# A change to a kernel

A Trainium2 kernel in raw Bass. Each change is traced through the code before it is run; then its result is given, and at the end why.

## The inputs

From the reference program:

~~~python
D_MODEL = 1024
BATCH = 1
SEQ = 256
DEPTH = 4
N_MIXERS = 3
N_MEM = 256
GRID_W = 64
HEAD_DIM = 64
ROPE_THETA = 10000.0
LN_EPS = 1e-5
RMS_EPS = 1e-6
MASK_VALUE = -1e30
FNET_GROUPS = 4
GQA_Q_HEADS = D_MODEL // HEAD_DIM
GQA_KV_HEADS = GQA_Q_HEADS // 4
Q_BLOCK = 128
DIL_PAIRS = ((128, 1), (512, 4), (2048, 16))
DIL_GROUPS = len(DIL_PAIRS)
DIL_HEADS = D_MODEL // HEAD_DIM
DIL_WIDTH = DIL_GROUPS * DIL_HEADS * HEAD_DIM
MEM_HEADS = 4
MEM_WIDTH = MEM_HEADS * HEAD_DIM
BRANCH_WIDTH = D_MODEL
INNER = BRANCH_WIDTH + MEM_WIDTH
TAIL = INNER + MEM_WIDTH
COLS_A = TAIL
COLS_B = GQA_Q_HEADS * HEAD_DIM + 2 * GQA_KV_HEADS * HEAD_DIM + TAIL
COLS_C = 3 * DIL_WIDTH + TAIL
N_LAYERS_A = (DEPTH + 2) // 3
N_LAYERS_B = (DEPTH + 1) // 3
N_LAYERS_C = DEPTH // 3
DEEPNORM_ALPHA = (2.0 * DEPTH) ** 0.25
DEEPNORM_BETA = (8.0 * DEPTH) ** -0.25
DEPTH_2 = 2
CHUNK = 128
D_MIX = D_MODEL
GMLP_HEADS = 4
GMLP_HEAD_DIM = 64
GMLP_W = GMLP_HEADS * GMLP_HEAD_DIM
SSD_HEADS = 6
def setup_inputs(seed=0):
    out = dict(first_inputs(seed))
    for name, value in second_inputs(seed + 1).items():
        if name != "x":
            out[name + "_2"] = value
    return out
def setup_inputs(seed=0):
    import zlib
    import numpy as np
    out = dict(_drawn_inputs(seed))
    spreads = {}
    factors = {'mem': 2.999,
     'w_mem_kv': 2.778,
     'q_norm_g': 8.0,
     'k_norm_g': 8.0,
     'gmlp_v_norm_g_2': 21.351,
     'gmlp_b_s_2': 8.0,
     'ssd_conv_b_2': 2.865,
     'ssd_norm_g_2': 4.023,
     'mla_q_norm_g_2': 8.0,
     'mla_kv_norm_g_2': 8.0,
     'final_norm_g_2': 22.465,
     'norm_mlp_g_2': 2.864}
    for name, (base, spread) in spreads.items():
        noise = np.random.default_rng([zlib.crc32(name.encode()), seed]).standard_normal(out[name].shape)
        drawn = base * np.exp(spread * noise) if base else spread * noise
        out[name] = __import__('jax').numpy.asarray(drawn.astype(out[name].dtype))
    for name, factor in factors.items():
        out[name] = (out[name] * factor).astype(out[name].dtype)
    return out
~~~

## The kernel

This version passes the check below. Parts that the changes do not touch are left out, as marked.

~~~python
from contextlib import ExitStack
import numpy as np
import concourse.bass as bass
from concourse import mybir
F32 = mybir.dt.float32
F32R = mybir.dt.float32r
I32 = mybir.dt.int32
ACT = mybir.ActivationFunctionType
ALU = mybir.AluOpType
AX = mybir.AxisListType
P = 128
S = 256
NB = S // P
D = 1024
KT = D // P
DH = 64
# ... lines 17 to 22 left out
YT = INNER // P
# ... lines 24 to 46 left out
RAW_SLOTS = 3
SPLIT_SLOTS = 3
UNIT = 2048
# ... lines 50 to 53 left out
def constants():
# ... lines 55 to 77 left out
    rc, rs = rope(t // 64, DH // 2)
# ... lines 79 to 100 left out
def build(nc, A, out):
    _, n_kept = constants()
    with ExitStack() as ctx:
        def sb(name, shape, dt=F32):
            return ctx.enter_context(nc.sbuf_tensor(name, shape, dt))
        w_raw = sb("w_raw", [P, RAW_SLOTS, UNIT])
        w_hi = sb("w_hi", [P, SPLIT_SLOTS, UNIT], F32R)
        w_lo = sb("w_lo", [P, SPLIT_SLOTS, UNIT], F32R)
# ... lines 109 to 116 left out
        gate = sb("gate", [P, YT, S])
# ... lines 118 to 141 left out
            def at(self, key):
                return self.order.setdefault(key, len(self.order) + 1)
            def after(self, key):
                return self.sem, self.at(key)
            def next(self, key):
                self.made += 1
                assert self.at(key) == self.made, (key, self.at(key), self.made)
                self.unit[key] = len(units) - 1
                return 1
        every = []
        product_done = Steps("product_done")
# ... lines 153 to 158 left out
        w_rounded = Steps("w_rounded")
        w_split = Steps("w_split")
# ... lines 161 to 197 left out
        w_loaded = [ctx.enter_context(nc.semaphore(f"w_loaded{i}")) for i in range(RAW_SLOTS)]
# ... lines 199 to 207 left out
        units = []
# ... lines 209 to 278 left out
        for nm, n in (("mix", 8), ("mlp", 8), ("conv_w", 20), ("conv_b", 5), ("cq", 3), ("ckv", 2), ("ssd", 3), ("bs", 4)):
# ... lines 280 to 313 left out
        def _(pe):
            def unit(source):
                u = len(units)
                units.append(source)
                pe.wait_ge(w_split.sem, w_split.at(u))
# ... lines 319 to 330 left out
            def feature_major(key, b, source, act, reader=act_read, hidden=None):
# ... lines 332 to 336 left out
                _, kts, n = source
# ... lines 338 to 348 left out
            def token_major(keys, banks, sources, act, reader=act_read, hidden=None, opened=True, closed=True):
# ... lines 350 to 355 left out
                for s, source in enumerate(sources):
                    u, w = unit(source)
                    _, kts, n = source
                    step = kts if hidden is None else 2
                    for k2, b in [(k2, b) for k2 in range(0, kts, step) for b in range(NB)]:
# ... lines 361 to 370 left out
                        elif b == NB - 1:
                            i.then_inc(product_done.sem, product_done.next(("unit", u)))
# ... lines 373 to 382 left out
            def hidden_from_rows(L, b0):
                for b in range(NB):
                    for j in range(4):
# ... lines 386 to 389 left out
                            left[b0 + j] = tiles_read.after((L, "zt", j))
# ... lines 391 to 397 left out
                        if b == NB - 1:
                            i.then_inc(product_done.sem, product_done.next((L, "zt", j)))
            def stream_tiles(L, added, n):
                for j in (2 * n, 2 * n + 1):
                    if 4 + j in left:
                        pe.wait_ge(*left[4 + j])
                    left[4 + j] = tiles_read.after((L, "zt", j))
# ... lines 405 to 409 left out
                    i.then_inc(product_done.sem, product_done.next((L, "zt", j)))
# ... lines 411 to 440 left out
            def memory_heads(L, qT_, steps):
# ... lines 442 to 444 left out
                pe.wait_ge(act_read.sem, act_read.at((L, "qm")))
# ... lines 446 to 455 left out
            def out_product(L, i):
                for n in range(2):
# ... lines 458 to 467 left out
                    for k0, kts in ((8, 2), (0, 4), (4, 4)):
                        u, w = unit(rows_of(A["w_out"][i], k0 * P, kts, n * 512, 512))
                        for b in range(NB):
# ... lines 471 to 474 left out
                            if k0 == 4:
                                m.then_inc(product_done.sem, product_done.next((L, "wo", n, b)))
                            elif b == NB - 1:
                                m.then_inc(product_done.sem, product_done.next(("unit", u)))
# ... lines 479 to 488 left out
            for j in range(4):
                pe.wait_ge(r_ready.sem, r_ready.at(("mem", "t", j)))
# ... lines 491 to 500 left out
            i.then_inc(product_done.sem, product_done.next(("mem", "v")))
            unit_done[u] = ("mem", "v")
            for li, (kind, j) in enumerate(LAYERS):
# ... lines 504 to 511 left out
                if kind == "a":
# ... lines 513 to 517 left out
                    for g in range(4):
                        for b in range(NB):
# ... lines 520 to 526 left out
                            i.then_inc(product_done.sem, product_done.next((L, "f1", g, b)))
# ... lines 528 to 530 left out
                    for t in range(4):
                        pe.wait_ge(act_read.sem, act_read.at((L, "f1", t, 0)))
                        pe.wait_ge(dve_read.sem, dve_read.at((L, "f1", t, 1)))
# ... lines 534 to 545 left out
                elif kind == "b":
# ... lines 547 to 568 left out
                    pe.wait_ge(act_read.sem, act_read.at((L, "qm")))
# ... lines 570 to 587 left out
                else:
                    w = A["w_in_c"][0]
                    gates(L, w, 3 * DIL_W, hidden=L, qT_=c_qmT)
                    chunks = [(s, g) for g in range(3) for s in range(2)] + [(2, g) for g in range(3)]
# ... lines 592 to 642 left out
                    for half in range(2):
# ... lines 644 to 647 left out
                        for g in range(3):
                            for s in range(2):
                                for t in range(2):
                                    pe.wait_ge(act_read.sem, act_read.at((L, half, "xt", s, g, t)))
# ... lines 652 to 659 left out
            for j in range(4):
                pe.wait_ge(tiles_read.sem, tiles_read.at((L, "zt", j)))
                n = j // 2
                for b in range(NB):
# ... lines 664 to 673 left out
                    elif b == NB - 1:
                        i.then_inc(product_done.sem, product_done.next(("xt", j)))
            for l in range(2):
# ... lines 677 to 681 left out
                def proj(nm, banks, c0, n, hidden=None):
                    token_major([(L, nm, b) for b in range(NB)], banks, [rows_of(w, kh * 512, 4, c0, n) for kh in range(2)], hT, hidden=hidden)
                proj("cq", CQ_BANK, C_DT, DTQ, hidden=(L, "mix"))
                proj("ck", CK_BANK, C_CKV, KVR)
                for u, n in enumerate((256, 256, 128)):
                    feature_major((L, "xbc", u), XBC_BANK[u], rows_of(w, 0, KT, C_XBC + u * 256, n), hT, reader=xbc_scaled)
                    if u == 0:
# ... lines 689 to 692 left out
                        left[RMS_BANK] = act_read.after((L, "rms"))
                        for b in range(NB):
                            i = nc.tensor.matmul(bank[RMS_BANK][:, b * P:(b + 1) * P], S_(8 + b, 1).to_broadcast([P, P]), ident, start=True, stop=True)
                        i.then_inc(product_done.sem, product_done.next((L, "rms")))
                tiles = [(cqt, SSD_H + k * P, "cq") for k in range(3)] + [(ckt, k * P, "ck") for k in range(2)]
                for t in range(3):
                    for nm in ("cq", "ck"):
                        for b in range(NB):
                            pe.wait_ge(latent_normal.sem, latent_normal.at((L, nm, b)))
                    transposes((L, "lt", t), LATENT_BANK[t],
                               [a[:, b, at:at + P] for a, at, _ in tiles[2 * t:2 * t + 2] for b in range(NB)], r_ready)
                proj("uv", [2, 3], C_UV, UV)
                pe.wait_ge(ws_loaded, 16 * (l + 1))
                transposes((L, "wst"), 4, [ws_raw[:, h, :] for h in range(4)], dve_read)
                u, wq = unit(rows_of(A["mla_w_qb_2"][l], 0, 3, 0, 576))
# ... lines 708 to 724 left out
                left[1] = dve_read.after((L, "cum"))
                o = bank[1]
                nc.tensor.matmul(o[:, 0:12], K("upto"), dtA, start=True, stop=True)
                nc.tensor.matmul(o[:, 12:24], K("ones"), dtA, start=True, stop=True).then_inc(product_done.sem, product_done.next((L, "cum")))
                for c in range(NB):
                    for g in range(2):
# ... lines 731 to 733 left out
                        left[n_b] = dve_read.after((L, "rc", c, g))
# ... lines 735 to 739 left out
                        i.then_inc(product_done.sem, product_done.next((L, "rc", c, g)))
                pe.wait_ge(gmlp_ready.sem, gmlp_ready.at((L, "v")))
                pe.wait_ge(dve_read.sem, dve_read.at((L, "wst")))
                if 1 in left:
                    pe.wait_ge(*left[1])
                left[1] = gating_read.after((L, "gm"))
# ... lines 746 to 749 left out
                i.then_inc(product_done.sem, product_done.next((L, "gm")))
# ... lines 751 to 755 left out
                for g in range(2):
                    if g == 1:
                        pe.wait_ge(product_done.sem, product_done.at((L, "cb", 0)))
# ... lines 759 to 762 left out
                    i.then_inc(product_done.sem, product_done.next((L, "cb", g)))
# ... lines 764 to 773 left out
                u, wkv = unit(rows_of(A["mla_w_kvb_2"][l], 0, 2, 0, 768))
                pe.wait_ge(r_ready.sem, r_ready.at((L, "lt", 2)))
                for n in range(2):
                    for b in range(NB):
# ... lines 778 to 780 left out
                        left[n_b] = act_read.after((L, "kv", n, b))
# ... lines 782 to 784 left out
                        i.then_inc(product_done.sem, product_done.next((L, "kv", n, b)))
                unit_done[u] = (L, "kv", 1, 1)
                for c in range(NB):
# ... lines 788 to 792 left out
                    left[n_b] = state_read.after((L, "yd", c))
# ... lines 794 to 796 left out
                    i.then_inc(product_done.sem, product_done.next((L, "yd", c)))
                pe.wait_ge(act_read.sem, act_read.at((L, "st")))
                for g in range(2):
                    left[1] = state_read.after((L, "yo", g))
                    if g == 1:
                        pe.wait_ge(product_done.sem, product_done.at((L, "yo", 0)))
                    i = nc.tensor.matmul(bank[1][:, 192 * g:192 * g + 192], xbcT[64 * g:64 * g + 64, 4, 3 + P:3 + S],
                                         st_sb[64 * g:64 * g + 64, :], start=True, stop=True)
                    i.then_inc(product_done.sem, product_done.next((L, "yo", g)))
# ... lines 806 to 812 left out
                pe.wait_ge(gating_read.sem, gating_read.at((L, "gm")))
# ... lines 814 to 852 left out
                for n in range(2):
                    for kh in range(2):
                        token_major([(L, "wo", n, b) for b in range(NB)], [2 * n, 2 * n + 1],
                                    [rows_of(A["w_out_2"][l], kh * 512, 4, n * 512, 512)],
                                    lambda k, b: rT(4 * kh + k, b), reader=dve_read, opened=kh == 0, closed=kh == 1)
                        if (n, kh) == (1, 0):
                            stream_tiles((L, "mlp"), (L, "wo"), 0)
                stream_tiles((L, "mlp"), (L, "wo"), 1)
                def up(e):
                    for u in range(2):
                        feature_major((L, "up", e, u), (2 * e + u) % 4,
                                      rows_of(A["mlp_w1_2"][l], 0, KT, (2 * e + u) * 256, 256), hT,
                                      hidden=(L, "mlp") if e + u == 0 else None)
                def down(e):
                    for u in range(2):
                        pe.wait_ge(r_ready.sem, r_ready.at((L, "up", e, u)))
# ... lines 869 to 872 left out
                    down_done[L, e] = unit_done[len(units) - 1]
                for e in range(9):
                    if e < 8:
                        up(e)
                    if e > 0:
                        down(e - 1)
        N_UNITS = len(units)
        @block.sync
        def _(sp):
            def load_unit(u):
                source, kts, n = units[u]
                sp.dma_start(w_raw[:, u % RAW_SLOTS, 0:kts * n].rearrange("p (k n) -> p k n", k=kts), source)\
                    .then_inc(w_loaded[u % RAW_SLOTS], 16)
            sp.dma_start(const[:, 0:P], A["const"][:, 0:P]).then_inc(ident_loaded, 16)
            load_unit(0)
            sp.dma_start(mem_in, A["mem"][0].rearrange("(b p) d -> p b d", p=P)).then_inc(mem_loaded, 16)
# ... lines 889 to 898 left out
            for nm in ("norm_mix_g_2", "norm_mlp_g_2", "ssd_conv_w_2", "ssd_conv_b_2", "mla_q_norm_g_2", "mla_kv_norm_g_2",
                       "ssd_norm_g_2", "gmlp_b_s_2"):
                a = A[nm]
# ... lines 902 to 906 left out
            for nm in ("q_norm_g", "k_norm_g", "gmlp_v_norm_g_2", "ssd_dt_bias_2", "ssd_a_log_2", "ssd_d_2"):
                flat = A[nm].rearrange("l n -> (l n)")
# ... lines 909 to 911 left out
            for u in range(RAW_SLOTS, N_UNITS):
                sp.wait_ge(w_split.sem, w_split.at(u - RAW_SLOTS))
                load_unit(u)
                for l, key in enumerate((("c0", "wo", 1, 1), ("d0", "wst"))):
                    if u == product_done.unit[key] + RAW_SLOTS + 1:
# ... lines 917 to 925 left out
        def _(pool):
            at = 0
            for a in (A["ln_in_g"], A["ln_in_b"], A["ln_g"], A["ln_b"]):
                flat = a if len(a.shape) == 1 else a.rearrange("l n -> (l n)")
# ... lines 930 to 940 stand in the diff
                _, kts, n = units[u]
                act.wait_ge(w_loaded[u % RAW_SLOTS], 16 * (u // RAW_SLOTS + 1))
                if u >= SPLIT_SLOTS:
                    act.wait_ge(product_done.sem, product_done.at(unit_done[u - SPLIT_SLOTS]))
                nc.scalar.activation(w_hi[:, u % SPLIT_SLOTS, 0:kts * n], w_raw[:, u % RAW_SLOTS, 0:kts * n], ACT.Copy).then_inc(w_rounded.sem, w_rounded.next(u))
            def round_weights(key, ahead=SPLIT_SLOTS):
                for u in range(w_rounded.made, min(N_UNITS, product_done.unit[key] + 1 + ahead)):
# ... lines 948 to 980 left out
            def gates(L, dst):
                evac((L, "qm"), flat2(dst), bank[0][:, :], scale=0.125)
                for u in range(5):
                    evac((L, "gate", u), flat2(gate[:, 2 * u:2 * u + 2, :]), bank[GATE_BANK[u]][:, :], ACT.Silu)
            def gates_and_memory(L, dst):
                evac((L, "qm"), flat2(dst), bank[0][:, :], scale=0.125)
                for u in range(4):
                    evac((L, "gate", u), flat2(gate[:, 2 * u:2 * u + 2, :]), bank[GATE_BANK[u]][:, :])
                    attend((L, "m"), MEMORY_STEPS[u])
                act.wait_ge(act_read.sem, act_read.at((L, "gate", 3)))
                nc.scalar.activation(flat2(gate[:, 0:8, :]), flat2(gate[:, 0:8, :]), ACT.Silu).then_inc(gate_ready.sem, gate_ready.next(L))
                evac((L, "gate", 4), flat2(gate[:, 8:10, :]), bank[GATE_BANK[4]][:, :], ACT.Silu)
                attend((L, "m"), MEMORY_STEPS[4])
            def hidden_hi(L, nxt, tiles, tiles_there):
                for j in range(4):
                    act.wait_ge(tiles_there.sem, tiles_there.at((L, "zt", j)))
# ... lines 997 to 999 left out
            for j in range(4):
                act.wait_ge(product_done.sem, product_done.at(("mem", "t", j)))
                nc.scalar.activation(flat2(r_hi[:, 2 * j:2 * j + 2, :]), bank[4 + j][:, :], ACT.Copy).then_inc(split_hi.sem, split_hi.next(("mem", j)))
# ... lines 1003 to 1009 left out
            hidden_hi("in", "a0", split_t, tiles_read)
# ... lines 1011 to 1014 left out
            evac(("mem", "k"), flat2(mkT[:, :, :]), bank[4][:, :])
            evac(("mem", "v"), flat2(mv[:, :, :]), bank[5][:, :])
            for li, (kind, j) in enumerate(LAYERS):
# ... lines 1018 to 1020 left out
                if kind == "a":
                    gates_and_memory(L, qmT)
                    for g in range(4):
                        evac((L, "f1", g, 0), spectra[:, 0, g, :], bank[2 * (g % 3)][:, :])
# ... lines 1025 to 1036 left out
                else:
                    gates_and_memory(L, c_qmT)
                    chunks = [(s, g) for g in range(3) for s in range(2)] + [(2, g) for g in range(3)]
# ... lines 1040 to 1054 left out
                    for half in range(2):
                        for n, (s, g) in enumerate(chunks):
# ... lines 1057 to 1061 left out
                            if 1 <= n <= 6:
                                s, g = chunks[n - 1]
                                for t in range(2):
                                    evac((L, half, "xt", s, g, t), flat2((cqT if s == 0 else ckT)[:, g, 2 * t:2 * t + 2, :]),
                                         bank[4 + t][:, :], scale=0.125 if s == 0 else 1.0)
                        dilated_heads(half, order[HEADS_BEFORE:])
                round_weights((L, "wo", 1, 0), SPLIT_SLOTS - 1)
# ... lines 1069 to 1076 left out
                round_weights((L, "wo", 1, 1))
            def row_squares(squares, a, total, key):
                if square_sum.made:
                    act.wait_ge(square_sum.sem, square_sum.made)
# ... lines 1081 to 1084 left out
            for l in range(2):
# ... lines 1086 to 1094 left out
                else:
                    round_weights(("d0", "dn", 1, 0), SPLIT_SLOTS - 1)
# ... lines 1097 to 1107 left out
                evac((L, "rms"), masked[:, 0, 0:S], bank[RMS_BANK][:, 0:S])
                for nm, a, c0, n, s0 in (("cq", cqt, SSD_H, Q_RANK, 0), ("ck", ckt, 0, KV_RANK, 2)):
                    for b in range(NB):
                        act.wait_ge(act_read.sem, act_read.at((L, nm, b)))
                        row_squares(split_t[:, 1, 0:n], a[:, b, c0:c0 + n], S_(44 + s0 + b, 1), (L, nm, b))
# ... lines 1113 to 1138 left out
                for c in range(NB):
                    for g in range(2):
                        round_weights((L, "rc", c, g))
                        act.wait_ge(dve_read.sem, dve_read.at((L, "rc", c, g)))
# ... lines 1143 to 1147 left out
                for n in range(2):
                    for b in range(NB):
                        evac((L, "kv", n, b), kvtok[:, b, n * 384:(n + 1) * 384], bank[KV_BANK[2 * n + b]][:, 0:384])
# ... lines 1151 to 1154 left out
                act.wait_ge(product_done.sem, product_done.at((L, "at")))
                nc.scalar.activation(flat2(r_hi[:, 0:2, :]), bank[GATING_BANK][:, :], ACT.Copy).then_inc(split_hi.sem, split_hi.next((L, "at")))
# ... lines 1157 to 1159 left out
                for what, h in attention_order(M_H, LONG, "tsv"):
                    if what == "s":
# ... lines 1162 to 1165 left out
                        for b, (c0, c1) in enumerate(((0, P), (P, P + S))):
# ... lines 1167 to 1189 left out
                round_weights((L, "wo", 1, 0), SPLIT_SLOTS - 1)
                hidden_hi((L, "mlp"), (L, "mlp"), split_t, tiles_read)
                round_weights((L, "wo", 1, 1))
                for n in range(2):
                    for b in range(NB):
                        act.wait_ge(dve_read.sem, dve_read.at((L, "wo", n, b)))
                        half_squares(L, "mlp", b, n)
                for e in range(8):
                    for u in range(2):
                        t = (2 * e + u) % 4
                        round_weights((L, "up", e, u))
                        act.wait_ge(product_done.sem, product_done.at((L, "up", e, u)))
                        if 2 * e + u >= 2:
                            act.wait_ge(r_ready.sem, r_ready.at((L, "up", (2 * e + u - 2) // 2, u)))
                        relu = masked[:, u, :]
                        nc.scalar.activation(relu, bank[t][:, :], ACT.Relu).then_inc(act_read.sem, act_read.next((L, "up", e, u)))
                        act.wait_ge(act_read.sem, act_read.at((L, "up", e, u)))
# ... lines 1207 to 1209 left out
                        nc.scalar.activation(flat2(r_hi[:, t0:t0 + 2, :]), relu, ACT.Square).then_inc(square_hi.sem, square_hi.next((L, "up", e, u)))
# ... lines 1211 to 1214 left out
                    half_squares("end", "end", b, n)
# ... lines 1216 to 1221 stand in the diff
            def tt(o, a, b, op):
# ... lines 1223 to 1227 left out
            MUL, ADD, SUB = ALU.mult, ALU.add, ALU.subtract
# ... lines 1229 to 1240 left out
            def split_hidden(L, nxt, b0, gain, shift, natural=False, js=range(4), next_gain=None):
# ... lines 1242 to 1252 stand in the diff
                            src, dst = bank[b0 + j][:, m * S:(m + 1) * S], t[:, m * S:(m + 1) * S]
# ... lines 1254 to 1260 left out
                        ins.then_inc(tiles_read.sem, tiles_read.next((L, "zt", j)))
                        if next_gain is not None:
                            dve.wait_ge(tiles_read.sem, tiles_read.made)
# ... lines 1264 to 1266 left out
                            ins.then_inc(tiles_gained.sem, tiles_gained.next((L, "zt", j)))
                    if j - 1 in js:
                        pair = slice(2 * j - 2, 2 * j)
                        there = tiles_read if next_gain is None else tiles_gained
                        dve.wait_ge(there.sem, there.at((L, "zt", j - 1)))
# ... lines 1272 to 1274 left out
                dve.wait_ge(h_ready.sem, h_ready.made)
# ... lines 1276 to 1287 left out
                v.scalar_tensor_tensor(S_(10 + b, 1), mean, -1.0, S_(8 + b, 1), MUL, MUL).then_inc(row_stats.sem, row_stats.next((L, b)))
# ... lines 1289 to 1301 stand in the diff
                        v.tensor_copy(flat2(r_hi[:, pair, :]), t).then_inc(gated_hi.sem, gated_hi.next((L, j)))
                    else:
                        dve.wait_ge(gated_hi.sem, gated_hi.at((L, j)))
                        v.tensor_tensor(flat2(r_lo[:, pair, :]), t, flat2(r_hi[:, pair, :]).bitcast(F32), SUB).then_inc(r_ready.sem, r_ready.next((L, j)))
                        dve.wait_ge(r_ready.sem, r_ready.made)
# ... lines 1307 to 1328 left out
            for j in range(4):
# ... lines 1330 to 1343 stand in the diff
            for li, (kind, j) in enumerate(LAYERS):
# ... lines 1345 to 1357 stand in the diff
                        gated(L, t, (L, "f2", t), bank[2 * (t % 2)][:, :])
                elif kind == "b":
                    dve.wait_ge(rows_b_loaded, 16 * ROW_B_DMAS)
                    for n, g in enumerate((q_gain, k_gain)):
# ... lines 1362 to 1370 left out
                                tt(o4[:, :, r, :], s4[:, :, r, :], g4[:, :, 1 - r, :], MUL)
# ... lines 1372 to 1377 stand in the diff
                    ts(ssq, ssq, 1.0 / DH, 1e-6, MUL, ADD)
                    rs = S_(200, 40)
# ... lines 1380 to 1385 stand in the diff
                            r5 = rot.rearrange("p (h f r e) -> p h f r e", f=2, r=2, e=16)
# ... lines 1387 to 1394 left out
                            if n == 0:
                                v.tensor_tensor(s3, s3, rb.unsqueeze(2).to_broadcast([P, nh, DH]), MUL).then_inc(roped.sem, roped.next((L, "q", b)))
                                dve.wait_ge(roped.sem, roped.made)
                            else:
                                for r in range(2):
                                    ins = v.tensor_tensor(k_dup[:, b, :, r, :], s3, rb.unsqueeze(2).to_broadcast([P, nh, DH]), MUL)
                                    if r == 1:
                                        ins.then_inc(roped.sem, roped.next((L, "k", b)))
                                        dve.wait_ge(roped.sem, roped.made)
                                    else:
                                        link(ins)
                    def head_out(i):
                        parts = parts_after(i, 4, MEM_HEADS + HEADS - 1)
                        group = (i + 1) // 4 - 1
                        if parts:
                            if i == 3:
                                dve.wait_ge(act_read.sem, act_read.at((L, "gate", 4)))
                            gated(L, group - 1 if group else 4, b_out_key(L, group), bank[B_OUT_BANK[group]][:, :], parts)
                    attend((L, "h"), MEM_HEADS + HEADS, LONG, head_out)
                else:
# ... lines 1415 to 1418 left out
                    for half in range(2):
# ... lines 1420 to 1429 stand in the diff
                                dst = c_rot[:, b, :]
# ... lines 1431 to 1433 left out
                                for r in range(2):
                                    sr = sin_t[:, b, r * 32:(r + 1) * 32].unsqueeze(1).to_broadcast([P, 8, 32])
                                    ins = v.tensor_tensor(c3, s4[:, :, 1 - r, :], sr, MUL)
                                    if r:
                                        ins.then_inc(dve_read.sem, dve_read.next((L, half, "p", s, g, b)))
                                        dve.wait_ge(dve_read.sem, dve_read.made)
# ... lines 1440 to 1442 left out
                                    if r:
                                        ins.then_inc(roped.sem, roped.next((L, half, s, g, b)))
                                        dve.wait_ge(roped.sem, roped.made)
                                    else:
# ... lines 1447 to 1453 stand in the diff
                                                          scalar=BIG, op0=ADD, op1=ALU.min, accum_out=S_(16 + 4 * (i % PROBS), 1)).then_inc(dve_read.sem, dve_read.next((L, half, "s", i)))
# ... lines 1455 to 1459 left out
                            else:
                                parts = parts_after(i, 8, 15)
                                j = (i + 1) // 8 - 1
                                if parts:
# ... lines 1464 to 1470 stand in the diff
                normal_half(L, bank[1][:, :])
                if li < len(LAYERS) - 1:
                    split_hidden(L, LAYER_NAMES[li + 1], 4, *ln_cols(li + 1))
                else:
# ... lines 1475 to 1481 stand in the diff
            def rms(L, key, b):
# ... lines 1483 to 1488 left out
            for l in range(2):
# ... lines 1490 to 1492 left out
                for b in range(NB):
                    rms(L, "mix", b).then_inc(row_scales.sem, row_scales.next(((L, "mix"), b)))
                if l == 0:
                    dve.wait_ge(a_exp.sem, a_exp.at(0))
# ... lines 1497 to 1502 stand in the diff
                ts(S_(106, 2), S_(46, 2), 1.0 / KV_RANK, 1e-6, MUL, ADD)
                rsqrt(S_(108, 4), S_(104, 4), S_(112, 4))
                for i, (nm, a, c0, n) in enumerate((("cq", cqt, SSD_H, Q_RANK), ("ck", ckt, 0, KV_RANK))):
                    for b in range(NB):
                        v.tensor_scalar(a[:, b, c0:c0 + n], a[:, b, c0:c0 + n], S_(108 + 2 * i + b, 1), None, MUL).then_inc(latent_normal.sem, latent_normal.next((L, nm, b)))
                        dve.wait_ge(latent_normal.sem, latent_normal.made)
# ... lines 1509 to 1511 left out
                dve.wait_ge(steps_in.sem, steps_in.made)
# ... lines 1513 to 1518 left out
                    tt(kt3[:, :, 16 * r:16 * r + 16], ku[:, :, 16 - 16 * r:32 - 16 * r], sin_m[:, :, 16 * r:16 * r + 16], MUL)
# ... lines 1520 to 1526 stand in the diff
                def convolve(tiles):
                    for t in tiles:
                        dve.wait_ge(xbc_scaled.sem, xbc_scaled.at((L, "xbc", t // 2)))
                        ts(conv[:, t, :], xbcT[:, t, 3:3 + S], cw[:, 15 + t:16 + t], cb[:, t:t + 1], MUL, ADD)
# ... lines 1531 to 1555 left out
                stt(q, q, 1.0, w1, ADD, MUL)
                dt = S_(452, 12)
# ... lines 1558 to 1564 stand in the diff
                ts(S_(268, 2), S_(48, 2), 1.0 / 256, 1e-6, MUL, ADD)
                rsqrt(S_(270, 2), S_(268, 2), S_(272, 2))
                for b in range(NB):
# ... lines 1568 to 1574 stand in the diff
                v.tensor_copy(S_(130, 6), cum[:, 6:12])
# ... lines 1576 to 1588 stand in the diff
                    ins = v.scalar_tensor_tensor(uu, og[:, k, :, :], col("bs", l)[:, k:k + 1], uu, ADD, MUL)
                ins.then_inc(gating_read.sem, gating_read.next((L, "gm")))
# ... lines 1591 to 1602 left out
                for b in range(NB):
# ... lines 1604 to 1606 left out
                           sin_m[:, b, 16 * r:16 * r + 16].unsqueeze(1).to_broadcast([P, M_H, 16]), MUL)
                    tt(qr, qr, cos_m[:, b, :].unsqueeze(1).to_broadcast([P, M_H, M_ROPE]), MUL)
# ... lines 1609 to 1615 stand in the diff
                        for h in range(3):
                            i = c * SSD_H + 3 * g + h
# ... lines 1618 to 1623 stand in the diff
                for b in range(NB):
                    kk = ktok[:, b, :].rearrange("p (h d) -> p h d", h=M_H)
# ... lines 1626 to 1628 left out
                        ins.then_inc(roped.sem, roped.next((L, "k")))
# ... lines 1630 to 1639 stand in the diff
                                    S_(142 + 3 * g, 3).unsqueeze(2).to_broadcast([P, 3, DH]), MUL).then_inc(state_read.sem, state_read.next((L, "yo", g)))
                dve.wait_ge(state_read.sem, state_read.made)
# ... lines 1642 to 1645 left out
                def split_lo(key, dst, src, hi, flow, gain=None):
# ... lines 1647 to 1649 left out
                    else:
                        for m, g in enumerate(gain):
                            ins = v.scalar_tensor_tensor(dst[:, m * S:(m + 1) * S], src[:, m * S:(m + 1) * S], g,
                                                         hi[:, m * S:(m + 1) * S].bitcast(F32), MUL, SUB)
                        ins.then_inc(flow.sem, flow.next(key))
# ... lines 1655 to 1661 stand in the diff
                                dve.wait_ge(exp_done.sem, exp_done.at((L, h - 2, b)))
# ... lines 1663 to 1670 left out
                    elif what == "t":
# ... lines 1672 to 1674 left out
                        for b, (c0, c1) in enumerate(((0, P), (P, P + S))):
# ... lines 1676 to 1692 left out
                for n in range(2):
                    for b in range(NB):
                        add_rows((L, "wo", n, b), n, b, bank[2 * n + b])
                    split_hidden((L, "mlp"), (L, "mlp"), 4, col("mlp", l), None, js=range(2 * n, 2 * n + 2))
                for b in range(NB):
                    link(rms(L, "mlp", b))
# ... lines 1699 to 1704 stand in the diff
                        t0 = 4 * (e % 2) + 2 * u
                        v.tensor_tensor(flat2(r_lo[:, t0:t0 + 2, :]), f, flat2(r_hi[:, t0:t0 + 2, :]).bitcast(F32), SUB).then_inc(r_ready.sem, r_ready.next((L, "up", e, u)))
                        dve.wait_ge(r_ready.sem, r_ready.made)
                for n in range(2):
                    for b in range(NB):
                        add_rows((L, "dn", n, b), n, b, bank[4 + 2 * n + b], factor=S_(10 + b, 1))
                        if n == 1 and l == 1:
                            link(rms("end", "end", b))
# ... lines 1713 to 1715 left out
        for steps in every:
            assert steps.made == len(steps.order)
_INS = ["x", "mem", "ln_in_g", "ln_in_b", "w_mem_kv", "w_in_a", "w_in_b", "q_norm_g", "k_norm_g", "w_in_c", "w_out", "ln_g",
# ... lines 1719 to 1733 left out
~~~

## The check

Each version is built for the chip and then run in the instruction-level simulator with its race detector on. The run must end, and the outputs must be finite and agree with the reference within bounds. A version can fail by a data race, a semaphore race, a deadlock, NaN or inf, wrong values, a read of memory that it has not written, or a refusal by the build. The simulator fills memory that was never written with NaN and refuses most reads of bytes that still belong to an earlier tile.

## Change 1, to the kernel above

~~~diff
--- before.py
+++ after.py
@@ -930,11 +930,6 @@
                 n = flat.shape[0] // P
                 pool.dma_start(rows_a[at:at + n, :], flat.rearrange("(k p) -> k p", p=P)).then_inc(rows_a_loaded, 16)
                 at += n
-            for u, (_, kts, n) in enumerate(units):
-                pool.wait_ge(w_rounded.sem, w_rounded.at(u))
-                s, m = u % SPLIT_SLOTS, kts * n
-                nc.gpsimd.tensor_tensor(w_lo[:, s, 0:m], w_raw[:, u % RAW_SLOTS, 0:m], w_hi[:, s, 0:m].bitcast(F32),
-                                               ALU.subtract).then_inc(w_split.sem, w_split.next(u))
         @block.scalar
         def _(act):
             def round_unit(u):
@@ -1216,6 +1211,16 @@
         @block.vector
         def _(dve):
             v = nc.vector
+            def weights(key, ahead=SPLIT_SLOTS - 1):
+                for u in range(w_split.made, min(N_UNITS, product_done.unit[key] + 1 + ahead)):
+                    _, kts, n = units[u]
+                    s, m = u % SPLIT_SLOTS, kts * n
+                    dve.wait_ge(w_rounded.sem, w_rounded.at(u))
+                    v.tensor_tensor(w_lo[:, s, 0:m], w_raw[:, u % RAW_SLOTS, 0:m], w_hi[:, s, 0:m].bitcast(F32), ALU.subtract)\
+                        .then_inc(w_split.sem, w_split.next(u))
+            def product(key):
+                weights(key)
+                dve.wait_ge(product_done.sem, product_done.at(key))
             def link(ins):
                 ins.then_inc(vector_step.sem, vector_step.next(vector_step.made))
                 dve.wait_ge(vector_step.sem, vector_step.made)
@@ -1242,11 +1247,11 @@
                 tiles = split_t if next_gain is None else masked
                 for j in range(js[0], js[-1] + 2):
                     if j in js:
-                        dve.wait_ge(product_done.sem, product_done.at((L, "zt", j)))
+                        product((L, "zt", j))
                         if j >= 2:
                             dve.wait_ge(h_ready.sem, h_ready.at((nxt, j - 2)))
                         if next_gain is not None and j >= 2:
-                            dve.wait_ge(product_done.sem, product_done.at(("xt", 0) if j == 2 else ("x", 1, 0)))
+                            product(("xt", 0) if j == 2 else ("x", 1, 0))
                         t = split_t[:, j % 2, :]
                         for m in range(2):
                             k = 2 * j + m
@@ -1289,13 +1294,13 @@
             def normal_half(L, src):
                 v.tensor_scalar(z[:, 1, 0:512], src, S_(154, 1), S_(9, 1), SUB, MUL).then_inc(rows_normal_v.sem, rows_normal_v.next(L))
             def softmax_max(L, i, src, key):
-                dve.wait_ge(product_done.sem, product_done.at(key))
+                product(key)
                 v.tensor_reduce(S_(16 + 4 * (i % PROBS), 2), src.rearrange("p (b k) -> p b k", b=NB), AX.X, ALU.max, negate=True).then_inc(row_max.sem, row_max.next((L, i)))
             def gated(L, j, key, src, parts=range(3)):
                 t, pair = split_t[:, 0, :], slice(2 * j, 2 * j + 2)
                 for part in parts:
                     if part == 0:
-                        dve.wait_ge(product_done.sem, product_done.at(key))
+                        product(key)
                         v.scalar_tensor_tensor(t, src, 1.0 / ALPHA, flat2(gate[:, pair, :]), MUL, MUL).then_inc(out_read.sem, out_read.next(key))
                     elif part == 1:
                         dve.wait_ge(out_read.sem, out_read.at(key))
@@ -1330,14 +1335,17 @@
                 dve.wait_ge(split_hi.sem, split_hi.at(("mem", j)))
                 v.tensor_tensor(flat2(r_lo[:, 2 * j:2 * j + 2, :]), bank[4 + j][:, :], flat2(r_hi[:, 2 * j:2 * j + 2, :]).bitcast(F32), SUB)\
                     .then_inc(r_ready.sem, r_ready.next(("mem", "t", j)))
+            weights(("mem", "k"), 0)
             dve.wait_ge(x_loaded, 256)
             for b in range(NB):
                 for n in range(2):
                     link(v.bn_stats(S_(128 + 12 * b + 6 * n, 6), x_in[:, b, n * 512:(n + 1) * 512]))
                 row_norm("in", b)
             normal_half("in", x_in[:, 1, 0:512])
+            weights(("mem", "v"), 0)
             dve.wait_ge(act_read.sem, act_read.at(("cols", "a")))
             split_hidden("in", "a0", 0, *ln_cols(0))
+            weights(("a0", "qm"))
             dve.wait_ge(consts_loaded, 32)
             dve.wait_ge(tables_rounded.sem, tables_rounded.at(0))
             v.tensor_tensor(flat2(dft_lo[:, :, :]), const_once, flat2(dft_hi[:, :, :]).bitcast(F32), SUB).then_inc(tables_split.sem, tables_split.next("lo"))
@@ -1345,13 +1353,14 @@
                 L = f"{kind}{j}"
                 def mem_out(i):
                     if i == 3:
+                        weights((L, "gate", 4))
                         dve.wait_ge(gate_ready.sem, gate_ready.at(L))
                         dve.wait_ge(act_read.sem, act_read.at((L, "gate", 4)))
                         gated(L, 4, (L, "mo"), bank[7][:, :])
                 if kind == "a":
                     attend((L, "m"), MEM_HEADS, SHORT, mem_out)
                     for g in range(4):
-                        dve.wait_ge(product_done.sem, product_done.at((L, "f1", g, 1)))
+                        product((L, "f1", g, 1))
                         v.tensor_copy(spectra[:, 1, g, :], bank[2 * (g % 3) + 1][:, :]).then_inc(dve_read.sem, dve_read.next((L, "f1", g, 1)))
                         dve.wait_ge(dve_read.sem, dve_read.made)
                     for t in range(4):
@@ -1372,6 +1381,7 @@
                     ssq = S_(160, 40)
                     for b in range(NB):
                         for c in range(3):
+                            weights((L, "p", c, b))
                             dve.wait_ge(act_read.sem, act_read.at((L, "p", c, b)))
                         tt(b_sq, qkv[:, b, 0:1280], qkv[:, b, 0:1280], MUL)
                         link(v.tensor_reduce(ssq[:, 20 * b:20 * b + 20], b_sq.rearrange("p (h d) -> p h d", d=DH), AX.X, ALU.add))
@@ -1380,6 +1390,7 @@
                     rsqrt(rs, ssq, S_(240, 40))
                     for n, (c0, nh) in enumerate(((0, HEADS), (D, KV_HEADS))):
                         for b in range(NB):
+                            weights((L, "gate", 2 * n + b - 1) if n + b else (L, "qm"))
                             src = qkv[:, b, c0:c0 + nh * DH]
                             rot = b_rot[:, 0:nh * DH]
                             s5 = src.rearrange("p (h f r e) -> p h f r e", f=2, r=2, e=16)
@@ -1420,10 +1431,10 @@
                         chunks = [(s, g) for g in range(3) for s in range(2)]
                         for n, (s, g) in enumerate(chunks):
                             for b in range(NB):
-                                dve.wait_ge(product_done.sem, product_done.at((L, half, "p", s, g, b)))
+                                product((L, half, "p", s, g, b))
                                 if (half, n) > (0, 0):
                                     ph, pn = (half, n - 1) if n else (0, 5)
-                                    dve.wait_ge(product_done.sem, product_done.at((L, ph, "xt", *chunks[pn], 1)))
+                                    product((L, ph, "xt", *chunks[pn], 1))
                                 src = bank[CHUNK_BANKS[n][b]][:, :]
                                 s4 = src.rearrange("p (h r e) -> p h r e", r=2, e=32)
                                 s3 = src.rearrange("p (h d) -> p h d", d=DH)
@@ -1447,7 +1458,7 @@
                                         link(ins)
                         for what, i in attention_order(16, (NORMAL_LAG, LONG[1]), "tsv"):
                             if what == "s":
-                                dve.wait_ge(product_done.sem, product_done.at((L, half, "s", i)))
+                                product((L, half, "s", i))
                                 if i >= 2:
                                     dve.wait_ge(exp_done.sem, exp_done.at((L, half, i - 2)))
                                 v.tensor_tensor_reduce(out=masked[:, i % 2, :], in0=bank[i % 2][:, :], in1=mask[:, i % 2, :], scale=-1.0,
@@ -1464,7 +1475,7 @@
                                     gated(L, 2 * half + j, (L, half, "ao", j), bank[6 + j][:, :], parts)
                 for n in range(2):
                     for b in range(NB):
-                        dve.wait_ge(product_done.sem, product_done.at((L, "wo", n, b)))
+                        product((L, "wo", n, b))
                         link(v.bn_stats(S_(128 + 12 * b + 6 * n, 6), bank[2 * n + b][:, :]))
                         if n == 1:
                             row_norm(L, b, factor=ALPHA)
@@ -1475,7 +1486,7 @@
                     dve.wait_ge(act_read.sem, act_read.at(("cols", "b")))
                     split_hidden(L, LAYER_NAMES[li + 1], 4, *ln_cols(li + 1), natural=True, next_gain=col("mix", 0))
             def add_rows(key, n, b, o, factor=None):
-                dve.wait_ge(product_done.sem, product_done.at(key))
+                product(key)
                 xx = x[:, b, n * 512:(n + 1) * 512]
                 ins = v.tensor_tensor(xx, xx, o[:, :], ADD) if factor is None else v.scalar_tensor_tensor(xx, o[:, :], factor, xx, MUL, ADD)
                 ins.then_inc(dve_read.sem, dve_read.next(key))
@@ -1497,6 +1508,7 @@
                     ts(row[:, 652:664], row[:, 652:664], -1.0, None, MUL)
                 link(v.memset(xbcT[:, :, 0:3], 0.0))
                 for nm in ("cq", "ck"):
+                    weights((L, nm, NB - 1))
                     for b in range(NB):
                         dve.wait_ge(square_sum.sem, square_sum.at((L, nm, b)))
                 ts(S_(104, 2), S_(44, 2), 1.0 / Q_RANK, 1e-6, MUL, ADD)
@@ -1520,7 +1532,7 @@
                 tt(kr, kr, kt_, ADD)
                 dve.wait_ge(act_read.sem, act_read.at((L, "rms")))
                 for u, n in enumerate((2, 2, 1)):
-                    dve.wait_ge(product_done.sem, product_done.at((L, "xbc", u)))
+                    product((L, "xbc", u))
                     v.tensor_tensor(xbcT[:, 2 * u:2 * u + n, 3:3 + S], bank[XBC_BANK[u]][:, 0:n * S].rearrange("p (t s) -> p t s", t=n),
                                     masked[:, 0, 0:S].unsqueeze(1).to_broadcast([P, n, S]), MUL).then_inc(xbc_scaled.sem, xbc_scaled.next((L, "xbc", u)))
                 cw, cb = col("conv_w", l), col("conv_b", l)
@@ -1558,7 +1570,7 @@
                 ts(val, val, 0.0, None, ALU.max)
                 stt(dt, q, 2.0, val, MUL, ADD)
                 v.tensor_tensor(S_(64, 12).rearrange("p (b h) -> p b h", b=NB), dt.rearrange("p (b h) -> p b h", b=NB), a_neg[:, l, :].unsqueeze(1).to_broadcast([P, NB, SSD_H]), MUL).then_inc(steps_ready.sem, steps_ready.next((L, "dtA")))
-                dve.wait_ge(product_done.sem, product_done.at((L, "wst")))
+                product((L, "wst"))
                 v.tensor_tensor(wsT, bank[4][:, :].rearrange("p (h t) -> p h t", h=4), K("upto").unsqueeze(1).to_broadcast([P, 4, P]), MUL).then_inc(dve_read.sem, dve_read.next((L, "wst")))
                 for b in range(NB):
                     dve.wait_ge(square_sum.sem, square_sum.at((L, "uv", b)))
@@ -1568,7 +1580,7 @@
                     vv = uv[:, b, 256:512]
                     ins = v.scalar_tensor_tensor(vv, vv, S_(270 + b, 1), gv[:, l, :], MUL, MUL)
                 ins.then_inc(gmlp_ready.sem, gmlp_ready.next((L, "v")))
-                dve.wait_ge(product_done.sem, product_done.at((L, "cum")))
+                product((L, "cum"))
                 cum = S_(464, 24)
                 v.tensor_copy(cum, bank[1][:, 0:24]).then_inc(dve_read.sem, dve_read.next((L, "cum")))
                 dve.wait_ge(dve_read.sem, dve_read.made)
@@ -1576,13 +1588,13 @@
                 v.tensor_tensor(S_(124, 6), cum[:, 12:18], cum[:, 0:6], SUB).then_inc(steps_in.sem, steps_in.next((L, "end")))
                 for c in range(NB):
                     for g in range(2):
-                        dve.wait_ge(product_done.sem, product_done.at((L, "rc", c, g)))
+                        product((L, "rc", c, g))
                         for h in range(3):
                             i = c * SSD_H + 3 * g + h
                             ins = v.scalar_tensor_tensor(decay[:, i, :], bank[RC_BANK[2 * c + g]][:, h * P:(h + 1) * P], cum[:, i:i + 1],
                                                          K("future_st"), SUB, ADD)
                         ins.then_inc(dve_read.sem, dve_read.next((L, "rc", c, g)))
-                dve.wait_ge(product_done.sem, product_done.at((L, "gm")))
+                product((L, "gm"))
                 og = bank[1][:, :].rearrange("p (h c d) -> p h c d", h=4, c=NB)
                 for k in range(4):
                     uu = uv[:, :, k * DH:(k + 1) * DH]
@@ -1609,7 +1621,7 @@
                     ins = v.tensor_tensor(qr, qr, rot[:, b, :, :], ADD)
                     if b == 1:
                         ins.then_inc(roped.sem, roped.next((L, "q")))
-                dve.wait_ge(product_done.sem, product_done.at((L, "cb", 1)))
+                product((L, "cb", 1))
                 for c in range(NB):
                     for g in range(2):
                         dve.wait_ge(exp_seg.sem, exp_seg.at((L, c, g)))
@@ -1618,6 +1630,7 @@
                             ins = v.scalar_tensor_tensor(decay[:, i, :], decay[:, i, :], dt[:, i:i + 1],
                                                          bank[CB_BANK][:, g * S + c * P:g * S + (c + 1) * P], MUL, MUL)
                         ins.then_inc(decay_ready.sem, decay_ready.next((L, c, g)))
+                weights((L, "kv", 1, NB - 1))
                 for n in range(2):
                     for b in range(NB):
                         dve.wait_ge(act_read.sem, act_read.at((L, "kv", n, b)))
@@ -1630,10 +1643,10 @@
                 yf = flat2(y_b)
                 t3 = split_t[:, 0, 0:SSD_W]
                 for c in range(NB):
-                    dve.wait_ge(product_done.sem, product_done.at((L, "yd", c)))
+                    product((L, "yd", c))
                     v.tensor_tensor(y_b[:, c, :], y_b[:, c, :], bank[STATE_BANK[c]][:, 0:SSD_W], ADD).then_inc(state_read.sem, state_read.next((L, "yd", c)))
                 dve.wait_ge(state_read.sem, state_read.made)
-                dve.wait_ge(product_done.sem, product_done.at((L, "yo", 1)))
+                product((L, "yo", 1))
                 for g in range(2):
                     v.tensor_tensor(t3[:, 192 * g:192 * g + 192].rearrange("p (h d) -> p h d", h=3),
                                     bank[1][:, 192 * g:192 * g + 192].rearrange("p (h d) -> p h d", h=3),
@@ -1655,7 +1668,7 @@
                 split_lo((L, "at"), flat2(r_lo[:, 0:2, :]), bank[GATING_BANK][:, :], flat2(r_hi[:, 0:2, :]), r_ready)
                 for what, h in attention_order(M_H, (NORMAL_LAG, LONG[1]), "tsv"):
                     if what == "s":
-                        dve.wait_ge(product_done.sem, product_done.at((L, "s", h)))
+                        product((L, "s", h))
                         o = bank[4 + h % 2]
                         for b, (c0, c1) in enumerate(((0, P), (P, P + S))):
                             if h >= 2:
@@ -1699,6 +1712,7 @@
                     tt(S_(10 + b, 1), S_(8 + b, 1), S_(8 + b, 1), MUL)
                 for e in range(8):
                     for u in range(2):
+                        weights((L, "up", e, u))
                         dve.wait_ge(square_hi.sem, square_hi.at((L, "up", e, u)))
                         relu, f = masked[:, u, :], split_t[:, u, :]
                         tt(f, relu, relu, MUL)
~~~

### Trace

1. The diff in order.
 - Pool loop removed: `w_rounded` wait, `w_lo` subtract, `w_split` increment.
 - Vector gains `weights(key, ahead=2)`, which splits units up to `unit[key] + ahead`, and `product(key)`, which is `weights(key)` followed by the `product_done` wait.
 - `split_hidden`, `softmax_max` and `gated` take `product`.
 - Start-up gains `weights(("mem","k"),0)`, `weights(("mem","v"),0)` and `weights(("a0","qm"))`.
 - `mem_out` gains `weights((L,"gate",4))`; `f1` takes `product`.
 - Layer b gains weights per `("p",c,b)` and per gate/`qm` in the rope loop.
 - Layer c: `p`, `xt`, `s` and `wo` take `product`; so does `add_rows`.
 - The second half gains `weights((L,nm,NB-1))` for cq and ck ahead of the `square_sum` waits.
 - `xbc`, `wst`, `cum`, `rc`, `gm`, `cb`, `yd`, `yo` and `s` take `product`; `weights` is added before `kv` and in the up loop.

2. Operands of the moved subtract. It is a Vector `tensor_tensor` on SBUF, with `w_raw[:, u%3]` and `w_hi[:, u%3].bitcast(F32)` in and `w_lo` out. All start at partition 0, so the two-quadrant hang in the Trainium skill's VectorE page does not apply. Slots: w_raw is 3·2048·4 bytes, as before, so no space changes. The operation is legal.

3. Ordering of the slots. The Pool version waited for `w_rounded(u)`, which ACT increments after `product_done.at(unit_done[u-3])`. The Vector version keeps that wait. Hence the overwrite of `w_lo` slot u%3 still follows the last product on unit u-3, and reload of `w_raw` still follows `w_split.at(u-3)`. No race appears here. Numbers: for u=3, slot 0, ACT waits for unit 0's product, DVE waits for the rounding of 3, and SP loads 3 after split 0.

4. What does change: Pool split units on a queue of its own, as soon as each was rounded. DVE splits only at the places where `weights` stands in its program. The question at each place is whether DVE can wait on something that needs a unit not yet split.

5. MLP loop, as a middle case. Let the four `wo` units be W..W+3; up(0) is W+4 and W+5, up(1) W+6 and W+7, then down(0). `weights((L,"up",0,0))` reaches W+6. ACT has rounded W+6 by `round_weights((L,"wo",1,1))` with ahead 3, whose unit is W+3. `weights` for up(0,1) reaches W+7, which ACT rounds at `round_weights((L,"up",0,0))`, needing only W+4 done. For up(1,0), DVE wants W+8; ACT rounds it at up(0,1). DVE's next wait, `square_hi.at((L,"up",1,0))`, needs product W+6, already split. This place closes.

6. Second-half `wo`. The zt tiles 0 and 1 are streamed after unit W+2, so `product` reaches W+4; ACT's `round_weights((L,"wo",1,0), 2)` covers up to W+5. `add_rows` for n=1 reaches W+5. This closes by the ahead of 2 on both sides.

7. Layer c `out_product`: three units per n, U..U+5, with the `wo` keys on U+2 and U+5. `product((L,"wo",0,0))` splits up to U+4 and `product((L,"wo",1,0))` up to U+7. ACT's `round_weights((L,"wo",1,0), 2)` covers U+7, and rounding U+7 needs U+4's product, which was already split. This also closes.

8. The cq/ck place. PE order is `proj("cq", ...)`, `proj("ck", ...)`, then `feature_major((L,"xbc",0), ...)`. Each `proj` passes `[rows_of(w, kh * 512, 4, c0, n) for kh in range(2)]`, two sources, and `token_major` calls `unit(source)` once per source. Let the cq units be Q-1 and Q. Then ck is Q+1 and Q+2, and xbc 0 is Q+3. The non-final source takes the key `("unit", u)`, so `(L,"cq",b)` is recorded with unit Q.
 DVE runs:
 `weights((L, nm, NB - 1))` then `dve.wait_ge(square_sum.sem, square_sum.at((L, nm, b)))`.
 For nm="cq" the range ends at Q+1+2, exclusive, so the last split unit is Q+2. DVE then stops at `square_sum.at((L,"cq",0))`. Unit Q+3 would be split only by the next trip, nm="ck", whose unit is Q+2 and whose reach is Q+4.

9. Who increments `square_sum` for cq? ACT does, in `row_squares(..., (L, nm, b))`. Ahead of that loop in ACT's program stands `evac((L, "rms"), masked[:, 0, 0:S], bank[RMS_BANK][:, 0:S])`. That evacuation reads PSUM written by the matmuls under `if u == 0:`, which close with `product_done.next((L, "rms"))`. Its body is left out, but it is keyed by the product it reads, and a correct read needs that product.

10. Can the rms product come without Q+3? On PE the rms matmuls are issued after `feature_major((L, "xbc", 0), ...)` in the same loop trip. That call takes a unit, and `unit` does `pe.wait_ge(w_split.sem, w_split.at(u))` with u=Q+3. PE waits in its own program order, so rms cannot pass it.

11. Could an earlier DVE call have split Q+3 already? Before this place in layer half l=0, the calls are `product((L,"wo",1,1))`, the zt keys, `("xt",0)` and `("x",1,0)`. The printed PE code makes the xt products before the d-layer cq projection, so their unit is at most the last c0 unit. If cq follows directly, that is Q-2, reaching Q. Lines left out on Vector are unchanged, so they hold no call to `weights`. At l=1 the last call is `add_rows` for `dn` or a zt key, likewise before cq. The split count stands at Q+2.

12. The cycle, then: DVE waits for `square_sum` of cq; ACT waits for the rms product before it computes that sum; PE waits for `w_split` of Q+3; only DVE can raise that, after its present wait. Before the change Pool raised it independently. The cycle does not depend on timing.

13. Later places, briefly: `product((L,"xbc",0))` comes after the cq/ck loop, so it cannot help. `weights((L,"kv",1,NB-1))` stands before the act_read waits on kv, a sensible place. The start-up ACT lines that round the first units are left out and give no finding.

14. Weighing: no race or illegal operand was found. The wait cycle at cq is met on every schedule the first time the second half begins, at l=0, before any output is complete. The only unseen link is the product wait inside `evac`, which the PSUM read requires. The forecast is a deadlock.

Verdict before the run: it deadlocks (chance of passing: 5 in 100).

### Result

The version deadlocked.

~~~text
DeadlockException: Deadlock detected!
simulate(): machine quiescent with 40 timeline(s) still parked — deadlock:
  core 0 I-10148: parked on SemWait { wait: SyncWait { sync_type: semaphore, id: 146, ant_name: Some("w_loaded0"), wait_mode: sem_ge_imm, wait_value: Some(544), wait_reg: None }, receive_overhead_ns: 4 }
  core 0 I-12661: parked on SemWait { wait: SyncWait { sync_type: semaphore, id: 129, ant_name: Some("square_sum"), wait_mode: sem_ge_imm, wait_value: Some(5), wait_reg: None }, receive_overhead_ns: 11 }
  core 0 I-14043: parked on SemWait { wait: SyncWait { sync_type: semaphore, id: 96, ant_name: Some("barrier_Pool_Activation_PE_DVE_SP_gather"), wait_mode: sem_ge_imm, wait_value: Some(4), wait_reg: None }, receive_overhead_ns: 8 }
  core 0 I-4775: parked on SemWait { wait: SyncWait { sync_type: semaphore, id: 108, ant_name: Some("w_split"), wait_mode: sem_ge_imm, wait_value: Some(97), wait_reg: None }, receive_overhead_ns: 29 }
  core 0 I-4788: p
~~~

## Trying a fix

Steps 8 to 12 name the cycle: DVE waits for `square_sum` 5, PE for `w_split` 97, unit 96. `w_loaded0` 544 is unit 99, whose load needs split 96; ACT likely rounds ahead for rms. Unit 96 must be split before the first sum is awaited.

~~~diff
--- before.py
+++ after.py
@@ -1508,6 +1508,6 @@
                     ts(row[:, 652:664], row[:, 652:664], -1.0, None, MUL)
                 link(v.memset(xbcT[:, :, 0:3], 0.0))
+                weights((L, "ck", NB - 1))
                 for nm in ("cq", "ck"):
-                    weights((L, nm, NB - 1))
                     for b in range(NB):
                         dve.wait_ge(square_sum.sem, square_sum.at((L, nm, b)))
~~~

The ck key is on unit 95, so units up to 97 are split before any cq sum is awaited. That frees PE's unit 96 and the load of unit 99, in both layers. Unit 97 needs only product 94 and split 94 for its rounding. The main risk lies later: `product((L, "xbc", 2))` waits for the rounding of unit 100, whose place on ACT is left out. The MLP and `wo` places appear to close, so passing is likelier than not. Chance of passing: 66 in 100.

The patched version passed the check.

The passing run confirms that splitting through unit 97 ahead of the cq sums ends this deadlock; the patched version was not run on a chip. "needs only product 94 and split 94" is too narrow: ACT rounds in order, so unit 96 and product 93 come first. "ACT likely rounds ahead" guesses at left-out `evac`.

## Why change 1 failed

The rule is from the code: no wait may depend on work queued behind it on the same engine, loads and rounding on other engines included. Before the change, Pool split each unit once it was rounded, whatever Vector was waiting for. A chip would hang too: the Trainium skill's page on debugging hangs lists unsatisfiable semaphore waits as a cause.

The trace in hindsight. The forecast was right. Steps 8 and 10 decided it.

Step 12, "ACT waits for the rms product", misnames ACT's stop: ACT is parked earlier, on the load of unit 99, which SP withholds until 96 is split. The rms product is still missing, so the cycle holds. Step 14's "only unseen link is the product wait inside `evac`" is false likewise: the load wait comes first.

Step 11, "The split count stands at Q+2", is off by one: Q is 93, the last split unit is 95, the count is 96.

Step 11's "at most the last c0 unit" likely names the wrong layer: `N_LAYERS_A` is 2, so a second a layer likely stands between c0 and the second half; the reach of Q is not affected. Its "they hold no call to `weights`" is true of direct calls only: `softmax_max`, which now calls `product`, has no printed caller.

Steps 9 and 11 leaned on left-out lines. The failing run settles for step 11 that nothing earlier had split unit 96; step 9's product wait inside `evac` stays unseen.

To carry over. When work that other engines wait for moves from an otherwise independent queue onto a busy engine, check at each of that engine's waits that the work already done there covers every unit that the awaited result needs, prefetch and loads on the other engines included.
